# A change to a kernel

A Trainium2 kernel in raw Bass. Each change is traced through the code before it is run; then its result is given, and at the end why.

## The inputs

From the reference program:

~~~python
D_MODEL = 1024
BATCH = 1
SEQ = 1024
DEPTH = 1
GRID_W = 64
CTX_LEN = 256
N_HEADS = 8
N_KV_HEADS = 2
HEAD_DIM = 64
GROUP = N_HEADS // N_KV_HEADS
ATTN_W = N_HEADS * HEAD_DIM
KV_W = N_KV_HEADS * HEAD_DIM
WINDOW = 128
BLOCK = 128
HYENA_W = D_MODEL // 2
HYENA_ORDER = 2
FILTER_BANDS = 16
FILTER_EMB = 1 + 2 * FILTER_BANDS
FILTER_HIDDEN = 64
DECAY_TARGET = 1e-2
FAST_DECAY_PCT = 0.3
SLOW_DECAY_PCT = 1.5
ROPE_BASE = 10000.0
AXIS_ROT = HEAD_DIM // 2
N_EXPERTS = 16
EC_CAPACITY = 2
D_FF = 2048
N_BRANCHES = 2
EPS = 1e-6
NEG = -1e30
OFF_Q = 3 * HYENA_W
OFF_K = OFF_Q + ATTN_W
OFF_V = OFF_K + KV_W
OFF_G = OFF_V + KV_W
IN_W = OFF_G + N_BRANCHES * D_MODEL
kernel_name = 'hybrid_hyena_swa_ec_dit_layer'
~~~

The reference program's inputs, by name, type and shape:

~~~text
x: float32 [1, 1024, 1024]
c: float32 [1, 1024]
ctx: float32 [1, 256, 1024]
c_ctx: float32 [1024]
ada_w: float32 [1, 1024, 6144]
ada_b: float32 [1, 6144]
norm1: float32 [1, 1024]
norm2: float32 [1, 1024]
w_in: float32 [1, 1024, 4352]
conv_w: float32 [1, 3, 1536]
conv_b: float32 [1, 1536]
filt_w1: float32 [1, 33, 64]
filt_b1: float32 [1, 64]
filt_w2: float32 [1, 64, 64]
filt_b2: float32 [1, 64]
filt_w3: float32 [1, 64, 64]
filt_b3: float32 [1, 64]
filt_freq: float32 [1, 64]
filt_out: float32 [1, 64, 2048]
hyena_bias: float32 [1, 2, 512]
q_norm: float32 [1, 64]
k_norm: float32 [1, 64]
attn_sink: float32 [1, 8]
w_branch_a: float32 [1, 512, 1024]
w_branch_b: float32 [1, 512, 1024]
w_out: float32 [1, 1024, 1024]
router: float32 [1, 1024, 16]
w_gate: float32 [1, 16, 1024, 2048]
w_up: float32 [1, 16, 1024, 2048]
w_down: float32 [1, 16, 2048, 1024]
~~~

## The kernel

This version passes the check below. Parts that the changes do not touch are left out, as marked.

~~~python
from contextlib import ExitStack
import numpy as np
import concourse.bass as bass
from concourse import mybir
P = 128
D = 1024
L = 1024
LC = 256
KD = D // P
NT = L // P
NTC = LC // P
NTA = NT + NTC
LA = L + LC
HY = 512
NCH = HY // P
HC = HY // 2
ORD = 2
LQ = L // 4
# ... lines 19 to 21 left out
HD = 64
# ... lines 23 to 26 left out
CAP = 2 * L // NE
# ... lines 28 to 30 left out
EMB = 1 + 2 * BANDS
FH = 64
# ... lines 33 to 37 left out
H2 = 2 * FH
NEG = -1e30
GRID_W = 64
NG = NH + NKV
GRP = NH // NKV
ROT = HD // 2
# ... lines 44 to 54 left out
G_UNITS = 2 * D // UW
UNITS = QKV_UNITS + HY_UNITS + G_UNITS
FH2 = FF // D
HU = 4
# ... lines 59 to 70 left out
def shape_constants():
    f = np.float32
    t = np.linspace(0.0, 1.0, L, dtype=f)[:, None]
    w = (f(2.0 * np.pi) * np.arange(L, dtype=f)[:, None] / f(L)).astype(f)
    fr = np.linspace(1e-4, BANDS - 1, BANDS, dtype=f)[None, :]
    feat = np.concatenate([t, np.cos((fr * w).astype(f)), -np.sin((fr * w).astype(f))], axis=-1).astype(f)
# ... lines 77 to 79 left out
    order = np.concatenate([np.arange(q, L, 4) for q in range(4)])
    row = np.repeat(np.arange(L // GRID_W, dtype=f), GRID_W)
    col = np.tile(np.arange(GRID_W, dtype=f), L // GRID_W)
    inv = (f(10000.0) ** (-np.arange(0, ROT, 2, dtype=f) / f(ROT))).astype(f)
    ang = np.concatenate([row[:, None] * inv, col[:, None] * inv], axis=-1).astype(f)
    fq = np.pi * (2 * np.arange(LQ)[None, :] + 1) / (2 * L)
# ... lines 86 to 93 left out
    return {
        "sel": sel.reshape(NH, -1),
        "feat": np.ascontiguousarray(feat[order].T),
        "decay": np.ascontiguousarray((decay[order] / f(L)).reshape(NT, P, HY).transpose(1, 0, 2).reshape(P, -1)),
# ... lines 98 to 102 left out
def build(nc, A, out):
    root = ExitStack()
    with root:
        taken = []
        def sem(name):
            taken.append(nc.alloc_semaphore(name=name))
            return taken[-1]
# ... lines 110 to 114 left out
            def sb(name, shape, dt=F32):
                return stack.enter_context(nc.sbuf_tensor(name, shape, dt))
# ... lines 117 to 120 left out
        sb, _ = scope(root)
        g["z_dram"] = nc.dram_tensor("z_dram", [OFF_Q, L], F32).ap()
        g["gate_dram"] = nc.dram_tensor("gate_dram", [2 * D, L], F32).ap()
        g["yb_dram"] = nc.dram_tensor("yb_dram", [NH * HD, L], F32).ap()
        g["mb_dram"] = nc.dram_tensor("mb_dram", [D, L // 2], F32).ap()
        g["xn2_dram"] = nc.dram_tensor("xn2_dram", [L, D], F32).ap()
        g["ident"] = sb("ident", [P, P])
        g["ones"] = sb("ones", [P, P])
        g["cols1"] = sb("cols1", [P, 80])
# ... lines 130 to 132 left out
        g["g1row"] = sb("g1row", [P, D])
        g["g2row"] = sb("g2row", [P, D])
        right, filters = ExitStack(), ExitStack()
        g["hid"] = right.enter_context(nc.sbuf_tensor("hid", [H2, L // 2], F32, side="right"))
        with ExitStack() as s12:
            sb12, _ = scope(s12)
            g["qkv"] = sb12("qkv", [P, NTA, QKV])
            g["sil"] = sb12("sil", [P, 2, KD])
            with ExitStack() as s:
                sbh, _ = scope(s)
                with ExitStack() as below:
                    g["ada"] = scope(below)[0]("ada", [P, 2 * D // 512, KD, 512])
# ... lines 145 to 147 left out
            g["tf"] = right.enter_context(nc.sbuf_tensor("dft_in", [P, 10, FC, LQ], F32, side="right"))
# ... lines 149 to 152 left out
        with ExitStack() as s:
            sby, _ = scope(s)
            with ExitStack() as below:
                sbw, _ = scope(below)
                g["wo_hi"], g["wo_lo"] = (sbw(n, [P, KD, D], F32R) for n in ("wo_hi", "wo_lo"))
            g["ya"] = sby("ya", [P, NCH, L])
            with ExitStack() as below:
                sbw, _ = scope(below)
                g["yb"], g["wa"], g["wb"] = (sbw(n, [P, NCH, D]) for n in ("yb_in", "w_a", "w_b"))
            hyena(g, right, filters)
            g["late"] = root.enter_context(nc.sbuf_tensor("late", [P, L], F32, side="right"))
            g["affT"] = g["late"][0:AFF, 0:L // 2]
            with ExitStack() as below:
                g["mT_hi"], g["mT_lo"] = (below.enter_context(nc.sbuf_tensor(n, [P, KD, L], F32R, side="right"))
                                          for n in ("mT_hi", "mT_lo"))
            g["ring"] = root.enter_context(nc.sbuf_tensor("ring", [P, RAW, 2048], F32, side="right"))
# ... lines 169 to 180 left out
def front(g):
    nc, sem, A = g["nc"], g["sem"], g["A"]
    ident, ones, cols1, cols2, mod = g["ident"], g["ones"], g["cols1"], g["cols2"], g["mod"]
    h_hi, h_lo, sil, qkv = g["h_hi"], g["h_lo"], g["sil"], g["qkv"]
    GROUPS = [(h, k) for h in range(3) for k in range(KD)]
    SECTIONS = 2 * D // 512
# ... lines 187 to 189 left out
    groups += [(2, t, None) for t in range(NTA)]
# ... lines 191 to 201 left out
    with ExitStack() as s:
        sb, ps = g["scope"](s)
        sig = sb("sig", [P, 2 * KD])
        ss, rt, r0, tt = (sb(n, [P, NTA]) for n in ("ss", "rt", "r0", "tt"))
        scale = sb("mod_scale", [P, KD, 2])
        ssq, root, rstd, tmp = (sb(n, [P, NTA, NG]) for n in ("ssq", "q_root", "rstd", "q_tmp"))
        w = sb("w_raw", [P, 2, KD, UW])
        w_hi, w_lo = [sb("w_hi0", [P, KD, UW], F32R)], [sb("w_lo0", [P, KD, UW], F32R)]
        with ExitStack() as below:
# ... lines 211 to 213 left out
            ub = sbb("ub", [P, L + 2])
            work = sbb("work", [P, 4 * NG * ROT])
            zs = sbb("zs", [P, 2, L])
            ada2 = sbb("ada_rest", [P, KD, UW])
            acc = sbb("ada_acc", [P, 2, UW])
            wrow = sbb("wrow", [P, NG, HD])
            cos, sin = sbb("cos", [P, NT, ROT]), sbb("sin", [P, NT, ROT])
            xn = sbb("xn", [P, NG, HD])
# ... lines 222 to 228 stand in the diff
        sq = work[:, 0:NG * HD]
        rope = [work[:, NG * ROT * i:NG * ROT * (i + 1)].rearrange("p (h d) -> p h d", d=ROT) for i in range(4)]
        spare = g["qkv"][:].rearrange("p t n -> p (t n)")
        feat, w1 = spare[0:EMB, 0:L], spare[0:EMB, L:L + 2 * H2].rearrange("e (a h) -> e a h", a=2)
        w2, w3 = (spare[0:H2, 6144 + H2 * i:6144 + H2 * i + H2] for i in range(2))
        vec = spare[0:H2, 6144 + 2 * H2:6144 + 2 * H2 + 4]
# ... lines 235 to 246 stand in the diff
        ada_in = [sem(f"ada_in{i}") for i in range(SECTIONS)]
        x_in = [sem(f"x_in{i}") for i in range(NTA // 2)]
        consts = sem("consts")
        rows_t, cols_ready = sem("rows_t"), sem("cols_ready")
        sig_ready, sil_ready = sem("sig_ready"), sem("sil_ready")
        section_done, section_copied, mod_t = sem("section_done"), sem("section_copied"), sem("mod_t")
        mod_ready = sem("mod_ready")
        ss_ready, root_ready, norm_step, xn_ready = sem("ss_ready"), sem("root_ready"), sem("norm_step"), sem("xn_ready")
        x_t, h_f, h_f_act, hi_ready, lo_ready = sem("x_t"), sem("h_f"), sem("h_f_act"), sem("h_hi_ready"), sem("h_lo_ready")
        def tokens(h):
            return (512 * h, 512) if h < 2 else (L, LC)
# ... lines 258 to 268 left out
        ADA = 4 * D // UW
# ... lines 270 to 274 left out
        with nc.Block() as block:
            @block.sync
            def _(sp):
                at = 0
                for name, n in (("ada_b", 48), ("norm1", 8), ("norm2", 8), ("c", 8)):
                    sp.dma_start(rows1[at:at + n, :], A[name].rearrange("o (j p) -> (o j) p", p=P)).then_inc(rows_in, 16)
                    at += n
                sp.dma_start(rows1[at:at + 8, :], A["c_ctx"].rearrange("(j p) -> j p", p=P)).then_inc(rows_in, 16)
# ... lines 283 to 303 stand in the diff
                    c = unit_column(u)
                    sp.dma_start(w[:, u % 2], A["w_in"][0][:, c:c + UW].rearrange("(k p) n -> p k n", p=P))\
                      .then_inc(w_in[u % 2], 16)
                load(0)
                load(1)
# ... lines 309 to 315 left out
                for u in range(UNITS):
                    if 3 <= u + 2 < UNITS:
                        load(u + 2)
                    for m in ada_parts(u):
                        if m:
                            sp.wait_ge(acc_ready, m)
                        c = 2 * D + UW * m
                        sp.dma_start(ada2[:], A["ada_w"][0][:, c:c + UW].rearrange("(k p) n -> p k n", p=P))\
# ... lines 324 to 332 left out
            def _(pool):
                pool.memset(ident[:], 0.0).then_inc(consts, 1)
                pool.memset(ones[:], 1.0).then_inc(consts, 1)
                pool.wait_ge(consts, 2)
                pool.affine_select(out=ident[:], in_=ident[:], compare_op=ALU.not_equal, fill=1.0, base=0,
                                   pattern=[[-1, P]], channel_multiplier=1).then_inc(consts, 1)
                pool.memset(spare[0:H2, L:L + 2 * H2], 0.0).then_inc(f_zero, 1)
                pool.memset(spare[0:H2, 6144:6144 + 2 * H2], 0.0).then_inc(f_zero, 1)
# ... lines 341 to 356 stand in the diff
                        act.wait_ge(group_done, last[u - 2])
                    act.activation(w_hi[u % 2][:], w[:, u % 2], ACT.Copy).then_inc(w_hi_ready, 1)
                def evacuate(i):
                    u, c, h = groups[i]
                    act.wait_ge(group_done, i + 1)
                    src = pz[:, bank(i), :]
                    if u < QKV_UNITS:
                        act.activation(qkv[:, c, UW * u:UW * u + UW], src[:, 0:UW], ACT.Copy).then_inc(evacuated, 1)
                    elif u < QKV_UNITS + HY_UNITS:
# ... lines 366 to 368 left out
                        act.activation(ub[:, 1 + 512 * h:513 + 512 * h], src, ACT.Copy).then_inc(evacuated, 1)
                    else:
# ... lines 371 to 375 left out
                        act.activation(gs[:, n % 2, 512 * h:512 * h + 512], src, ACT.Sigmoid).then_inc(evacuated, 1)
# ... lines 377 to 380 left out
                def sine(layer):
                    act.wait_ge(f_step, 6 * (layer + 1))
                    act.activation(hid[:], un, ACT.Sin).then_inc(sin_ready, 1)
                for t in range(NTA):
                    act.wait_ge(x_in[t // 2], 16)
# ... lines 386 to 398 stand in the diff
                for i, (h, k) in enumerate(GROUPS):
                    a, n = tokens(h)
                    if i % 2:
                        v = int(h == 2)
                        act.wait_ge(x_t, i + 1)
                        if i >= 3:
                            act.wait_ge(lo_ready, i - 2)
                        act.activation(hf[:, i % 3, :n], p_x[:, i % 3, :n], ACT.Identity, bias=mod[:, k, v:v + 1],
# ... lines 407 to 410 left out
                    act.activation(h_hi[:, k, a:a + n], hf[:, i % 3, :n], ACT.Copy).then_inc(hi_ready, 1)
# ... lines 412 to 434 left out
            def _(dve):
                dve.wait_ge(rows_t, 1)
                dve.tensor_copy(cols1[:], p_rows[:, 0:80]).then_inc(cols_ready, 1)
                dve.tensor_copy(cols2[:], p_rows[:, 80:136]).then_inc(cols_ready, 1)
                dve.wait_ge(sig_ready, 1)
                dve.wait_ge(cols_ready, 2)
                dve.tensor_tensor(sil[:].rearrange("p s k -> p (s k)"), cols1[:, 64:80], sig[:], ALU.mult)\
                   .then_inc(sil_ready, 1)
                def weights_low(u):
                    dve.wait_ge(w_hi_ready, u + 1)
                    dve.tensor_tensor(w_lo[u % 2][:], w[:, u % 2], w_hi[u % 2][:].bitcast(F32), ALU.subtract)\
                       .then_inc(w_lo_ready, 1)
                def filter_layer(layer):
                    at = 6 * layer
                    dve.wait_ge(fz_ready, layer + 1)
                    if layer:
                        dve.wait_ge(sin_ready, layer)
                    dve.tensor_scalar(un, p_f[:], vec[:, layer:layer + 1], vec[:, 3:4], ALU.add, ALU.mult)\
                       .then_inc(f_step, 1)
                    dve.wait_ge(f_step, at + 1)
                    dve.tensor_scalar(kn, un, 1.0 / TWO_PI, MAGIC, ALU.mult, ALU.add).then_inc(f_step, 1)
                    dve.wait_ge(f_step, at + 2)
                    dve.tensor_scalar(kn, kn, -MAGIC, None, ALU.add).then_inc(f_step, 1)
                    dve.wait_ge(f_step, at + 3)
                    dve.scalar_tensor_tensor(out=un, in0=kn, scalar=-PI_HI, in1=un, op0=ALU.mult, op1=ALU.add)\
                       .then_inc(f_step, 1)
                    dve.wait_ge(f_step, at + 4)
                    dve.scalar_tensor_tensor(out=un, in0=kn, scalar=-PI_LO, in1=un, op0=ALU.mult, op1=ALU.add)\
# ... lines 463 to 477 stand in the diff
                dve.wait_ge(mod_ready, 2)
                for v in range(2):
                    dve.scalar_tensor_tensor(out=scale[:, :, v], in0=mod[:, 8:16, v], scalar=1.0,
                                             in1=cols1[:, 48:56], op0=ALU.add, op1=ALU.mult).then_inc(mod_ready, 1)
                dve.wait_ge(mod_ready, 4)
                def modulate(i):
# ... lines 484 to 488 left out
                    dve.tensor_scalar(hf[:, i % 3, :n], p_x[:, i % 3, :n], scale[:, k, v:v + 1], mod[:, k, v:v + 1],
                                      ALU.mult, ALU.add).then_inc(h_f, 1)
                def low_part(i):
# ... lines 492 to 494 left out
                    dve.tensor_tensor(h_lo[:, k, a:a + n], hf[:, i % 3, :n], h_hi[:, k, a:a + n].bitcast(F32),
                                      ALU.subtract).then_inc(lo_ready, 1)
                for i in range(len(GROUPS)):
                    if i % 2 == 0:
# ... lines 499 to 504 stand in the diff
                        weights_low(1)
                low_part(len(GROUPS) - 1)
                def ada_part(m):
                    dve.wait_ge(ada2_in, 16 * (m + 1))
# ... lines 509 to 511 left out
                    dve.tensor_scalar(a, ada2[:, 0, :], sil[:, 0, 0:1], None, ALU.mult).then_inc(acc_step, 1)
                    for k in range(1, KD):
                        dve.wait_ge(acc_step, (KD - 1) * m + k)
                        dve.scalar_tensor_tensor(out=a, in0=ada2[:, k, :], scalar=sil[:, 0, k:k + 1], in1=a,
                                                 op0=ALU.mult, op1=ALU.add)\
                           .then_inc(acc_step if k < KD - 1 else acc_ready, 1)
                def head_squares(i):
                    a = 0 if i < NT else NH
                    w_ = (NG - a) * HD
                    src = qkv[:, i, HD * a:HD * NG]
                    if i:
                        dve.wait_ge(ssq_ready, i + 1)
                    dve.tensor_tensor(sq[:, 0:w_], src, src, ALU.mult).then_inc(sq_ready, 1)
# ... lines 525 to 528 left out
                def norm_heads(i):
# ... lines 530 to 550 left out
                    s_ = sin[:, i, :].unsqueeze(1).broadcast_to([P, NG, ROT])
                    even, odd = xn[:, :, 0:HD:2], xn[:, :, 1:HD:2]
                    for r, a, b in zip(rope, (even, odd, even, odd), (c, s_, s_, c)):
# ... lines 554 to 558 left out
                def gate_rows():
                    dve.wait_ge(sums_done, ADA)
                    dve.tensor_tensor(mod[:, 16:48, 0], p_mod[:, 0:32], cols1[:, 16:48], ALU.add).then_inc(mod2_ready, 1)
                    dve.wait_ge(mod2_ready, 1)
                    dve.scalar_tensor_tensor(out=g["A2"][:], in0=mod[:, 32:40, 0], scalar=1.0, in1=cols1[:, 56:64],
# ... lines 564 to 568 left out
                    for q in range(4):
# ... lines 570 to 572 left out
                        dve.tensor_tensor(diag[:, q % 2], ident[:].unsqueeze(1).broadcast_to([P, 4, P]),
# ... lines 574 to 581 left out
                for u in range(UNITS):
                    if 2 <= u + 1 < UNITS:
                        weights_low(u + 1)
# ... lines 585 to 589 left out
                    if u == QKV_UNITS:
                        dve.wait_ge(small_in, 16 * (NG + 2))
                        dve.wait_ge(evacuated, first[QKV_UNITS])
                        for i in range(NTA):
                            head_squares(i)
                        dve.wait_ge(ssq_ready, NTA + 1)
# ... lines 596 to 598 left out
                    if QKV_UNITS < u <= QKV_UNITS + NTA:
# ... lines 600 to 602 left out
                    for c in range(2):
# ... lines 604 to 612 left out
                        dve.tensor_scalar(t1, b[:, 1:L + 1], cols2[:, 12 + n:13 + n], cols2[:, 36 + n:37 + n],
                                          ALU.mult, ALU.add).then_inc(conv_step, 1)
                        dve.wait_ge(conv_step, 2 * n + 1)
                        dve.scalar_tensor_tensor(out=t1, in0=b[:, 0:L], scalar=cols2[:, n:n + 1], in1=t1,
                                                 op0=ALU.mult, op1=ALU.add).then_inc(conv_step, 1)
                        dve.wait_ge(conv_step, 2 * n + 2)
                        dve.scalar_tensor_tensor(out=zs[:, n % 2, :], in0=b[:, 2:L + 2], scalar=cols2[:, 24 + n:25 + n],
# ... lines 620 to 623 left out
            def _(pe):
                def column_sums(m):
                    pe.wait_ge(acc_ready, m + 1)
                    for c in range(2):
                        mm = pe.matmul(p_mod[:, 2 * m + c:2 * m + c + 1], acc[:, m % 2, P * c:P * c + P], ones[:, 0:1],
                                       start=True, stop=True)
                    mm.then_inc(sums_done, 1)
                def project(i):
# ... lines 632 to 641 left out
                    for k in range(KD):
                        if h is None:
                            mm = three(pe, pz[:, bank(i), 0:UW], h_hi[:, k, P * c:P * c + P], h_lo[:, k, P * c:P * c + P],
                                       hi[:, k, :], lo[:, k, :], k == 0, k == KD - 1)
                        else:
                            mm = three(pe, pz[:, bank(i), :], hi[:, k, P * c:P * c + P], lo[:, k, P * c:P * c + P],
# ... lines 648 to 657 left out
                            pe.wait_ge(g_copied, q)
                        pe.matmul(p_g[:], ones[:], diag[:, q % 2].rearrange("p k n -> p (k n)"), start=True, stop=True)\
                          .then_inc(g_done, 1)
                pe.wait_ge(consts, 3)
                pe.wait_ge(rows_in, 80)
# ... lines 663 to 689 stand in the diff
                        pe.matmul(p_f[:], w3, hid[:], start=True, stop=True).then_inc(fz_ready, 1)
                    if i >= 3:
                        pe.wait_ge(h_f_act if (i - 3) % 2 else h_f, (i - 3) // 2 + 1)
                    tiles = range(4 * h, min(4 * h + 4, NTA))
                    pe.wait_ge(xn_ready, tiles[-1] + 1)
                    for n, t in enumerate(tiles):
                        mm = pe.transpose(p_x[:, i % 3, P * n:P * n + P], x[:, t, P * k:P * k + P], ident[:])
# ... lines 697 to 713 left out
def attention(g):
    nc, sem, A = g["nc"], g["sem"], g["A"]
    ident, qkv = g["ident"], g["qkv"]
    U = NT * NH
    SC = HD ** -0.5
    with ExitStack() as s:
        sb, ps = g["scope"](s)
# ... lines 721 to 753 left out
        def rows(kv):
            return slice(HD * kv, HD * kv + HD)
# ... lines 756 to 762 left out
        with nc.Block() as block:
            @block.sync
            def _(sp):
# ... lines 766 to 768 left out
                for h in range(2):
                    sp.dma_start(fout[FH * h:FH * h + FH].rearrange("h a b c -> h (a b c)"), A["filt_out"][0])\
# ... lines 771 to 800 left out
            def _(act):
                def q_high(n, bank):
# ... lines 803 to 805 left out
                    for kv in range(NKV):
                        ins = act.activation(qS[rows(kv), n % 3, kv].rearrange("p j t -> p (j t)"), bank[rows(kv), :],
                                             ACT.Copy)
                    ins.then_inc(qk_hi, 1)
                def k_high(job, src):
                    a, b = KEYS[job]
                    act.wait_ge(qk_turned, job)
                    for kv in range(NKV):
                        ins = act.activation(kS[rows(kv), kv, a:b], src[rows(kv), 0:b - a], ACT.Copy)
                    ins.then_inc(qk_hi, 1)
                def k_beside(job):
                    a, b = KEYS[job]
                    act.wait_ge(qk_hi, job)
                    for kv in range(NKV):
                        ins = act.activation(kS[rows(1 - kv), kv, a:b], kS[rows(kv), kv, a:b].bitcast(F32), ACT.Copy)
# ... lines 821 to 824 left out
                def context_copy(u):
# ... lines 826 to 830 left out
                    act.activation(pT[:, n % 2, kv, 3:5, j, :], p_c[:, 0:LC].rearrange("p (c t) -> p c t", t=P), ACT.Copy)\
# ... lines 832 to 835 left out
                def output_copy(n):
# ... lines 837 to 839 left out
                    act.activation(o_raw[:], p_o[:], ACT.Copy).then_inc(o_copied, 1)
# ... lines 841 to 864 left out
            def _(dve):
                def q_low(n, bank):
                    dve.wait_ge(qk_hi, q_job(n))
                    for kv in range(NKV):
                        ins = dve.tensor_tensor(qS[rows(1 - kv), n % 3, kv].rearrange("p j t -> p (j t)"), bank[rows(kv), :],
                                                qS[rows(kv), n % 3, kv].rearrange("p j t -> p (j t)").bitcast(F32),
                                                ALU.subtract)
                    ins.then_inc(qk_lo, 1)
                def k_low(job, src):
                    a, b = KEYS[job]
                    dve.wait_ge(qk_hi, job)
                    for kv in range(NKV):
                        ins = dve.tensor_tensor(k_lo[rows(kv), kv, a:b], src[rows(kv), 0:b - a],
                                                kS[rows(kv), kv, a:b].bitcast(F32), ALU.subtract)
# ... lines 879 to 921 left out
                for kv in range(NKV):
                    dve.tensor_scalar(k_lo[rows(1 - kv), kv], g["ones"][rows(1 - kv), 0:1].to_broadcast([HD, LA]), 0.0, None,
# ... lines 924 to 954 left out
            def _(pe):
                def turn_q(n, bank):
                    for j in range(GRP):
                        mm = pe.transpose(bank[:, P * j:P * j + P], qkv[:, n, P * j:P * j + P], ident[:])
                    mm.then_inc(qk_turned, 1)
                def turn_k(tiles, bank):
                    for i, t in enumerate(tiles):
                        mm = pe.transpose(bank[:, P * i:P * i + P], qkv[:, t, HD * NH:HD * NG], ident[:])
# ... lines 963 to 967 left out
                def scores(u):
# ... lines 969 to 972 left out
                    keys = slice(LC + P * b[0], LC + P * b[-1] + P)
# ... lines 974 to 986 left out
                def turn_probs(u):
# ... lines 988 to 991 left out
                    for i in range(c):
                        mm = pe.transpose(p_w[:, P * i:P * i + P], probs[:, u % 3, P * i:P * i + P], ident[:])
# ... lines 994 to 996 left out
                    for i in range(NTC):
                        at = P * (c + i)
                        mm = pe.transpose(p_c[:, P * i:P * i + P], probs[:, u % 3, at:at + P], ident[:])
# ... lines 1000 to 1020 left out
                def turn_r(n):
# ... lines 1022 to 1025 left out
                    pe.transpose(p_q[0:NH, 0:P], r[:, n % 2], ident[:]).then_inc(r_turned, 1)
# ... lines 1027 to 1068 left out
        mm = pe.matmul(out, table[:, h, P * c:P * c + P], x[:, h], start=first and h == 0, stop=last and h == FC - 1)
    return mm
def spectra(g, KS, ti):
    nc, sem, A = g["nc"], g["sem"], g["A"]
    hid, fpm, decay, tf, ya = g["hid"], g["fpm"], g["decay"], g["tf"], g["ya"]
    SETS = 2 * ORD
    with ExitStack() as s:
        sb, ps = g["scope"](s)
# ... lines 1077 to 1079 left out
        half = sb("k_half", [P, 2, 2, 2, HC])
# ... lines 1081 to 1093 left out
        with nc.Block() as block:
# ... lines 1095 to 1108 left out
            def _(pe):
                def filters(i):
                    o, ch = i // 2, HC * (i % 2)
                    for q in range(2):
# ... lines 1113 to 1115 left out
                        for h in range(FC):
                            at = 2 * P * q + P * h
                            for half_ in range(2):
                                rows = slice(FH * half_, FH * half_ + FH)
                                b = pj[:, (n + half_) % 4, h].rearrange("p (z n) -> p z n", z=2)
                                mm = pe.matmul(b, hid[rows, at:at + P], fpm[rows, o, :, ch:ch + HC], start=True, stop=True)
# ... lines 1122 to 1152 left out
            def _(act):
                for i in range(SETS):
                    for c in range(FC):
# ... lines 1156 to 1159 left out
                        act.activation(cp[:, k % 2].rearrange("p z n -> p (z n)"), pj[:, n % 4, 0], ACT.Copy)\
                           .then_inc(cp_ready, 1)
            @block.vector
            def _(dve):
                def filters(i):
# ... lines 1165 to 1167 left out
                    for q in Q:
# ... lines 1169 to 1174 left out
                        if q == 0:
# ... lines 1176 to 1180 left out
                            dve.scalar_tensor_tensor(out=row0[:], in0=bias[:, i % 2], scalar=2.0 / L, in1=row0[:],
# ... lines 1182 to 1188 left out
                def spectrum(i):
                    for c in range(FC):
# ... lines 1191 to 1196 left out
                        dve.tensor_tensor(half[:, k % 2, 0], cp[:, k % 2], other, ALU.add).then_inc(half_ready, 1)
                        dve.tensor_tensor(half[:, k % 2, 1], cp[:, k % 2], other, ALU.subtract).then_inc(freed, 1)
# ... lines 1199 to 1204 left out
                        dve.tensor_tensor(k4[:, 0], half[:, k % 2], odd, ALU.add).then_inc(ks_ready, 1)
                        dve.tensor_tensor(k4[:, 1], half[:, k % 2], odd, ALU.subtract).then_inc(freed, 1)
# ... lines 1207 to 1214 left out
def convolve(g, KS, ti):
    nc, sem, A = g["nc"], g["sem"], g["A"]
    ident, ya, tf = g["ident"], g["ya"], g["tf"]
    SETS = 2 * ORD
    N = SETS * FC
    with ExitStack() as s:
        sb, ps = g["scope"](s)
# ... lines 1222 to 1226 left out
        gate = sb("gate_in", [P, 2, L])
# ... lines 1228 to 1245 left out
        with nc.Block() as block:
            @block.sync
            def _(sp):
# ... lines 1249 to 1258 left out
                def load_merge_input(i, tile, src):
                    sp.wait_ge(spec_ready, 2 * FC * (i + 1))
                    sp.dma_start(tile[:], src.rearrange("(c p) n -> p c n", p=P)).then_inc(g["merge_in"], 16)
# ... lines 1262 to 1278 left out
            def _(pe):
                def turn(i):
                    if i >= 2:
                        pe.wait_ge(gated, 2 * (i - 1))
                    for par in range(2):
                        for q2 in range(2):
# ... lines 1285 to 1287 left out
                            for h in range(FC):
                                for j in range(2):
                                    at = 4 * P * h + 2 * q2 + par
                                    to = HC * h + P * j
                                    mm = pe.transpose(pj[:, n % 2, to:to + P],
                                                      ya[:, 2 * (i % 2) + j, at:at + 4 * P - 3:4], ident[:])
# ... lines 1294 to 1359 left out
            def _(act):
                def turned(i):
                    for par in range(2):
                        for q2 in range(2):
                            n = first_bank("turn", i) + 2 * par + q2
                            act.wait_ge(filled, n + 1)
                            act.activation(ut[:, i % 2, par, q2].rearrange("p h n -> p (h n)"), pj[:, n % 2], ACT.Copy)\
                               .then_inc(emptied, 1)
                def transformed(k):
                    for odd in range(2):
                        for bank in range(2):
# ... lines 1371 to 1374 left out
                            act.activation(cp[:, odd, bank], pj[:, n % 2], ACT.Copy).then_inc(emptied, 1)
                def branch(j):
# ... lines 1377 to 1379 left out
                    act.activation(staged[:], p_b[:, j % 2], ACT.Copy).then_inc(branch_read, 1)
# ... lines 1381 to 1404 left out
            def _(dve):
                half = wa[:].rearrange("p o (a z) n -> p o a z n", z=2)
                uv = wb[:].rearrange("p u (g z) n -> p u g z n", z=2)
                steps = 0
                def spectral(k):
# ... lines 1410 to 1412 left out
                    for odd in range(2):
                        dve.wait_ge(emptied, first_bank("forward", k) + 2 * odd + 2)
                        one, other = (cp[:, odd, bank].rearrange("p (z n) -> p z n", z=2) for bank in range(2))
                        dve.tensor_tensor(half[:, odd, 0], one, other, ALU.add).then_inc(step, 1)
                        if odd:
                            dve.tensor_tensor(half[:, 1, 1, 1], one[:, 0], other[:, 0], ALU.subtract).then_inc(step, 1)
                            dve.tensor_tensor(half[:, 1, 1, 0], one[:, 1], other[:, 1], ALU.subtract).then_inc(x_read, 1)
                        else:
                            dve.tensor_tensor(half[:, 0, 1], one, other, ALU.subtract).then_inc(x_read, 1)
# ... lines 1422 to 1427 left out
                    dve.tensor_tensor(x4[:, 0], half[:, 0], half[:, 1], ALU.add).then_inc(step, 1)
                    dve.tensor_tensor(x4[:, 1], half[:, 0], half[:, 1], ALU.subtract).then_inc(step, 1)
# ... lines 1430 to 1451 left out
                def gating(i):
                    dve.wait_ge(b_done, FC * (i + 1))
                    s_ = i % 2
                    dve.wait_ge(gate_in, 16 * (i + 1))
                    for j in range(2):
                        dve.tensor_tensor(ya[:, 2 * s_ + j, :].rearrange("p (n q) -> p n q", q=4),
# ... lines 1458 to 1465 left out
def merge(g):
    nc, sem, A = g["nc"], g["sem"], g["A"]
    ident, mod, A2, ring = g["ident"], g["mod"], g["A2"], g["ring"]
    ya, yb, wa, wb = g["ya"], g["yb"], g["wa"], g["wb"]
    mT_hi, mT_lo, wo_hi, wo_lo = g["mT_hi"], g["mT_lo"], g["wo_hi"], g["wo_lo"]
    wo = ring[:, 0:4].rearrange("p s n -> p (s n)").rearrange("p (k n) -> p k n", n=D)
    XB = 2
    with ExitStack() as s:
        sb, ps = g["scope"](s)
        sb("merge_inputs", [P, 3, NCH, D])
        x_new = sb("x_new", [P, XB, D])
        step = sb("m_step", [P, D])
        mb = step[:].rearrange("p (b n) -> p b n", b=2)
        xn = sb("x_normed", [P, 2, D])
# ... lines 1480 to 1482 left out
        junk = g["late"]
# ... lines 1484 to 1497 left out
        v_step, rt_ready, xn_ready = sem("v2_step"), sem("rt2_ready"), sem("xn2_ready")
# ... lines 1499 to 1515 left out
        def half(n):
            return slice(512 * n, 512 * n + 512)
        logit_bank = pj[:, 3, 0, 0:NT * NE].rearrange("p (t e) -> p t e", e=NE)
        with nc.Block() as block:
            @block.sync
            def _(sp):
                for i in range(M):
# ... lines 1523 to 1525 left out
                    sp.dma_start(gates[:, i % 2], g["gate_dram"][:, half(h)]
# ... lines 1527 to 1532 left out
                for t in range(NT):
                    if t >= XB:
                        sp.wait_ge(x_stored[t % XB], 16 * (t // XB))
                        sp.wait_ge(xn_ready, t - XB + 1)
# ... lines 1537 to 1547 left out
                sp.dma_start(g["out"][0, L - P:L, :], x_new[:, (NT - 1) % XB, :]).then_inc(x_stored[(NT - 1) % XB], 16)
# ... lines 1549 to 1553 left out
            def _(pe):
                def project(t, n):
# ... lines 1556 to 1561 left out
                    for k in range(KD):
                        at = slice(P * t, P * t + P)
                        mm = three(pe, pj[:, t % 2, n], mT_hi[:, k, at], mT_lo[:, k, at],
                                   wo_hi[:, k, half(n)], wo_lo[:, k, half(n)], k == 0, k == KD - 1)
                    return mm
                pe.wait_ge(g["merge_in"], 48)
                for kind, t in jobs:
# ... lines 1569 to 1585 left out
                    elif kind == "h":
                        pe.wait_ge(xn_ready, t + 1)
# ... lines 1588 to 1607 left out
            def _(act):
                def out_high(k, n):
                    act.activation(wo_hi[:, k, half(n)], wo[:, k, half(n)], ACT.Copy).then_inc(wo_high, 1)
                for i in range(M):
# ... lines 1612 to 1617 left out
                    act.activation(mT_hi[:, j, half(h)], ta[:, i % 2], ACT.Copy).then_inc(mt_hi, 1)
# ... lines 1619 to 1621 left out
                for t in range(NT):
# ... lines 1623 to 1625 left out
                    act.activation(junk[:], x_new[:, t % XB, :], ACT.Square, accum_out=ss[:, t:t + 1]).then_inc(sq_ready, 1)
                    act.wait_ge(v_step, 6 * t + 1)
                    act.activation(rt[:, t:t + 1], ss[:, t:t + 1], ACT.Sqrt).then_inc(rt_ready, 1)
                    act.wait_ge(xn_ready, t + 1)
# ... lines 1630 to 1638 left out
            def _(dve):
# ... lines 1640 to 1673 left out
                def new_rows(t):
# ... lines 1675 to 1684 left out
                    dve.tensor_scalar(ss[:, c], ss[:, c], 1.0 / D, EPS, ALU.mult, ALU.add).then_inc(v_step, 1)
# ... lines 1686 to 1690 left out
                    dve.tensor_scalar(xn[:, t % 2, :], xt, rs[:, c], None, ALU.mult).then_inc(xn_ready, 1)
# ... lines 1692 to 1725 left out
def load_unit(sp, g, e, i):
    if i < GU:
        c, q = divmod(i, 2 * HU)
        w = g["A"]["w_gate"] if q < HU else g["A"]["w_up"]
        rows, columns = slice(256 * (q % HU), 256 * (q % HU) + 256), slice(D * c, D * c + D)
    else:
        j = i - GU
        w, rows, columns = g["A"]["w_down"], slice(256 * j, 256 * j + 256), slice(0, D)
    src = w[0][bass.ds(e, 1), rows, columns].rearrange("e (k p) n -> p (e k) n", p=P)
    sp.dma_start(g["ring"][:, i % RAW].rearrange("p (k n) -> p k n", k=2), src).then_inc(g["raw_in"][i % RAW], 16)
def choice(g):
    nc, sem = g["nc"], g["sem"]
    aff, ident = g["affT"], g["ident"]
    R = CAP // 8
    with ExitStack() as s:
        sb, ps = g["scope"](s)
# ... lines 1742 to 1750 left out
        with nc.Block() as block:
# ... lines 1752 to 1785 left out
            def _(pe):
                pe.wait_ge(as_float, 1)
                pe.transpose(p_c[:, 0, 0:AFF], vals[:], ident[0:AFF, 0:AFF])
                pe.transpose(p_c[:, 0, 256:256 + AFF], idx_f[:], ident[0:AFF, 0:AFF]).then_inc(turned, 1)
# ... lines 1790 to 1793 left out
def experts(g):
    nc, sem, A = g["nc"], g["sem"], g["A"]
    ident, A2, mod, g2row = g["ident"], g["A2"], g["mod"], g["g2row"]
    idx, gate, ring, raw_in = g["idx"], g["gate"], g["ring"], g["raw_in"]
    with ExitStack() as s:
        sb, ps = g["scope"](s)
# ... lines 1800 to 1823 left out
        with nc.Block() as block:
# ... lines 1825 to 1863 left out
            def _(act):
                def high_part(e, i, before=None):
# ... lines 1866 to 1868 left out
                    act.activation(r_hi[:, i % PARTS], ring[:, i % RAW], ACT.Copy).then_inc(hi_ready, 1)
                def turn_x(e, q, n, bank):
# ... lines 1871 to 1876 left out
                    act.activation(x_hi[:, 4 * q:4 * q + 4, :], xf[:, q], ACT.Copy).then_inc(turn_hi, 1)
                def body(e, first, last):
                    for i in range(EU):
# ... lines 1880 to 1887 left out
                        if i in TURN_AT:
# ... lines 1889 to 1894 left out
                            act.activation(a_hi[:, 4 * q:4 * q + 4, :].rearrange("p k m -> p (k m)"), p_t[:, q % 2],
                                           ACT.Copy).then_inc(turn_hi, 1)
# ... lines 1897 to 1902 left out
            def _(dve):
# ... lines 1904 to 1915 left out
                def body(e, first, last):
                    for i in range(EU):
# ... lines 1918 to 1946 left out
                        if i == EU - 1:
                            dve.wait_ge(gate_ready, e + 1)
                            for h in range(2) if last else (slice(0, D),):
                                half = slice(512 * h, 512 * h + 512) if last else h
# ... lines 1951 to 2036 left out
def kernel(**inputs):
# ... lines 2038 to 2042 left out
    A = {n[3:]: nc.dram_tensor(n, a.shape, mybir.dt.from_np(a.dtype), kind="ExternalInput").ap()
# ... lines 2044 to 2048 left out
~~~

## The check

Each version is built for the chip and then run in the instruction-level simulator with its race detector on. The run must end, and the outputs must be finite and agree with the reference within bounds. A version can fail by a data race, a semaphore race, a deadlock, NaN or inf, wrong values, a read of memory that it has not written, or a refusal by the build. The simulator fills memory that was never written with NaN and refuses most reads of bytes that still belong to an earlier tile. The race detector takes semaphore waits and drains, with what follows from them, as order. Queue order serves between TensorE's matmuls and transposes, except in the row-tile case below; on another engine it does not order a compute instruction's write after an earlier compute instruction's read, whatever the distance. It also counts as data races, when nothing orders them, two engines on one PSUM bank and 32-partition quadrant, reads included; two matmuls from different row tiles of one tiling mode into one bank and quadrant; and two Pool instructions in which different Q7 cores both read or both write the same 16 partitions, the cores being counted from each operand's start partition. A wait on an engine's compute instruction covers its earlier compute instructions. Most reads of SBUF or PSUM bytes last written under another tensor's name are refused, padding included.

## Change 1, to the kernel above

~~~diff
--- before.py
+++ after.py
@@ -222,7 +222,7 @@
         x = sb("x_in", [P, NTA, D])
         hf = sb("hf", [P, 3, 512])
         rows1, rows2 = sb("rows1", [80, P]), sb("rows2", [56, P])
-        sb("rest", [P, 1024])
+        junk = sb("junk", [P, D])[:]
         t1 = work[:, 0:L]
         gs = zs
         diag = work[:, 0:D].rearrange("p (b k n) -> p b k n", b=2, k=4)
@@ -235,12 +235,11 @@
         mod_rows = spare[0:2, 3072:3072 + 512 * SECTIONS].rearrange("o (s n) -> o s n", n=512)
         ada = g["ada"]
         un, kn, hid = spare[0:H2, 5120:5632], spare[0:H2, 5632:6144], g["hid"]
-        junk = hf[:].rearrange("p a n -> p (a n)")[:, 0:D]
         p_rows = ps("p_rows", [P, 512])
         p_f = p_g = p_rows
         p_mod = ps("p_mod", [P, 512])
         pz = ps("p_z", [P, BANKS, 512])
-        p_sec, p_x = pz[:, 0:2], pz[:, 3:6]
+        p_sec, p_x = pz[:, 0:3], pz[:, 3:6]
         rows_in, rows2_in = sem("rows_in"), sem("rows2_in")
         f_zero, f_in = sem("f_zero"), sem("f_in")
         fz_ready, f_step, sin_ready = sem("fz_ready"), sem("f_step"), sem("sin_ready")
@@ -283,21 +282,26 @@
                 sp.dma_start(rows2[0:36, :], A["conv_w"].rearrange("o r (j p) -> (o r j) p", p=P)).then_inc(rows2_in, 16)
                 sp.dma_start(rows2[36:48, :], A["conv_b"].rearrange("o (j p) -> (o j) p", p=P)).then_inc(rows2_in, 16)
                 sp.dma_start(rows2[48:56, :], A["hyena_bias"].rearrange("o r (j p) -> (o r j) p", p=P)).then_inc(rows2_in, 16)
-                def load_section(i):
-                    sp.dma_start(ada[:, i], A["ada_w"][0][:, 512 * i:512 * i + 512].rearrange("(k p) n -> p k n", p=P))\
-                      .then_inc(ada_in[i], 16)
+                def load_section(i, half):
+                    rows = slice(D // 2 * half, D // 2 * half + D // 2)
+                    src = A["ada_w"][0][rows, 512 * i:512 * i + 512].rearrange("(k p) n -> p k n", p=P)
+                    sp.dma_start(ada[:, i, KD // 2 * half:KD // 2 * half + KD // 2], src).then_inc(ada_in[i], 16)
                 def load_x(i):
                     src = A["x"][0, 2 * P * i:2 * P * i + 2 * P, :] if 2 * i < NT else A["ctx"][0]
                     sp.dma_start(x[:, 2 * i:2 * i + 2, :], src.rearrange("(t p) d -> p t d", p=P)).then_inc(x_in[i], 16)
-                load_section(0)
+                load_section(0, 0)
+                load_section(0, 1)
                 load_x(0)
-                load_section(1)
+                load_section(1, 0)
+                load_section(1, 1)
                 load_x(1)
                 load_x(2)
-                load_section(2)
+                load_section(2, 0)
                 load_x(3)
+                load_section(2, 1)
                 load_x(4)
-                load_section(3)
+                load_section(3, 0)
+                load_section(3, 1)
                 def load(u):
                     if u >= 2:
                         sp.wait_ge(w_lo_ready, u - 1)
@@ -341,16 +345,17 @@
             @block.scalar
             def _(act):
                 act.dma_start(feat, A["feat"]).then_inc(f_in, 16)
+                act.wait_ge(f_zero, 2)
+                for h in range(2):
+                    act.dma_start(w1[:, h, FH * h:FH * h + FH], A["filt_w1"][0]).then_inc(f_in, 16)
+                act.wait_ge(cols_ready, 1)
+                act.activation(sig[:], cols1[:, 64:80], ACT.Sigmoid).then_inc(sig_ready, 1)
                 for i, n in enumerate(("filt_b1", "filt_b2", "filt_b3", "filt_freq")):
                     for h in range(2):
                         act.dma_start(vec[FH * h:FH * h + FH, i:i + 1], A[n].rearrange("o h -> h o")).then_inc(f_in, 16)
-                act.wait_ge(f_zero, 2)
                 for h in range(2):
-                    act.dma_start(w1[:, h, FH * h:FH * h + FH], A["filt_w1"][0]).then_inc(f_in, 16)
                     for t, n in ((w2, "filt_w2"), (w3, "filt_w3")):
                         act.dma_start(t[FH * h:FH * h + FH, FH * h:FH * h + FH], A[n][0]).then_inc(f_in, 16)
-                act.wait_ge(cols_ready, 1)
-                act.activation(sig[:], cols1[:, 64:80], ACT.Sigmoid).then_inc(sig_ready, 1)
                 def high_part(u):
                     act.wait_ge(w_in[u % 2], 16 * (u // 2 + 1))
                     if u >= 2:
@@ -386,13 +391,10 @@
                     if t:
                         act.wait_ge(ss_ready, t)
                     act.activation(junk, x[:, t, :], ACT.Square, accum_out=ss[:, t:t + 1]).then_inc(ss_ready, 1)
-                    if t == 3:
+                    if t == 5:
                         sine(0)
                 act.wait_ge(norm_step, 1)
                 act.activation(rt[:], ss[:], ACT.Sqrt).then_inc(root_ready, 1)
-                for s_ in range(SECTIONS):
-                    act.wait_ge(section_done, s_ + 1)
-                    act.activation(mod_rows[:, s_, :], p_sec[0:2, s_ % 2, :], ACT.Copy).then_inc(section_copied, 1)
                 sine(1)
                 high_part(0)
                 act.wait_ge(mod_ready, 4)
@@ -463,15 +465,24 @@
                        .then_inc(f_step, 1)
                     dve.wait_ge(f_step, at + 5)
                     dve.tensor_scalar(un, un, 3.1415925, -3.1415925, ALU.min, ALU.max).then_inc(f_step, 1)
+                def copy_section(s_):
+                    dve.wait_ge(section_done, s_ + 1)
+                    dve.tensor_copy(mod_rows[:, s_, :], p_sec[0:2, s_ % 3, :]).then_inc(section_copied, 1)
+                def norm_tokens(a, b):
+                    for t in range(a, b):
+                        dve.tensor_scalar(x[:, t, :], x[:, t, :], r0[:, t:t + 1], None, ALU.mult).then_inc(xn_ready, 1)
+                copy_section(0)
+                copy_section(1)
                 dve.wait_ge(f_in, 16 * 15)
                 filter_layer(0)
+                filter_layer(1)
+                copy_section(2)
                 dve.wait_ge(ss_ready, NTA)
                 dve.tensor_scalar(ss[:], ss[:], 1.0 / D, EPS, ALU.mult, ALU.add).then_inc(norm_step, 1)
                 inverse_root(dve, root_ready, norm_step, 1, ss[:], rt[:], r0[:], tt[:])
-                for t in range(NTA):
-                    dve.tensor_scalar(x[:, t, :], x[:, t, :], r0[:, t:t + 1], None, ALU.mult).then_inc(xn_ready, 1)
-                filter_layer(1)
-                weights_low(0)
+                norm_tokens(0, 5)
+                copy_section(3)
+                norm_tokens(5, 7)
                 dve.wait_ge(mod_t, 1)
                 for v in range(2):
                     dve.tensor_tensor(mod[:, 0:16, v], p_mod[:, v:32:2], cols1[:, 0:16], ALU.add).then_inc(mod_ready, 1)
@@ -499,6 +510,10 @@
                         modulate(i)
                     if i:
                         low_part(i - 1)
+                    if i == 2:
+                        norm_tokens(7, NTA)
+                    if i == 6:
+                        weights_low(0)
                     if i == 8:
                         filter_layer(2)
                     if i == 12:
@@ -663,27 +678,32 @@
                 pe.wait_ge(rows2_in, 48)
                 pe.transpose(p_rows[:, 0:80], rows1[:], ident[0:80, 0:80])
                 pe.transpose(p_rows[:, 80:136], rows2[:], ident[0:56, 0:56]).then_inc(rows_t, 1)
-                pe.wait_ge(f_in, 16 * 15)
-                pe.wait_ge(cols_ready, 2)
-                pe.matmul(p_f[:], w1[:, 0, :], feat[:, 0:512], start=True, stop=False)
-                pe.matmul(p_f[:], w1[:, 1, :], feat[:, 512:L], start=False, stop=True).then_inc(fz_ready, 1)
+                def turn_section(s_):
+                    pe.wait_ge(section_copied, s_ + 1)
+                    for c in range(4 * s_, 4 * s_ + 4):
+                        mm = pe.transpose(p_mod[:, 2 * c:2 * c + 2], mod_rows[:, s_, P * (c % 4):P * (c % 4) + P],
+                                          ident[0:2, 0:2])
+                    return mm
                 pe.wait_ge(sil_ready, 1)
                 for s_ in range(SECTIONS):
                     if s_ == 2:
+                        pe.wait_ge(f_in, 16 * 15)
+                        pe.wait_ge(cols_ready, 2)
+                        pe.matmul(p_f[:], w1[:, 0, :], feat[:, 0:512], start=True, stop=False)
+                        pe.matmul(p_f[:], w1[:, 1, :], feat[:, 512:L], start=False, stop=True).then_inc(fz_ready, 1)
+                    if s_ == 3:
                         pe.wait_ge(sin_ready, 1)
                         pe.matmul(p_f[:], w2, hid[:], start=True, stop=True).then_inc(fz_ready, 1)
-                    pe.wait_ge(ada_in[s_], 16)
-                    if s_ >= 2:
-                        pe.wait_ge(section_copied, s_ - 1)
+                        pe.wait_ge(section_copied, 1)
                     for k in range(KD):
-                        mm = pe.matmul(p_sec[0:2, s_ % 2, :], sil[:, :, k], ada[:, s_, k, :],
+                        if k % (KD // 2) == 0:
+                            pe.wait_ge(ada_in[s_], 16 * (1 + k // (KD // 2)))
+                        mm = pe.matmul(p_sec[0:2, s_ % 3, :], sil[:, :, k], ada[:, s_, k, :],
                                        start=k == 0, stop=k == KD - 1)
                     mm.then_inc(section_done, 1)
-                pe.wait_ge(section_copied, SECTIONS)
-                for c in range(4 * SECTIONS):
-                    mm = pe.transpose(p_mod[:, 2 * c:2 * c + 2], mod_rows[:, c // 4, P * (c % 4):P * (c % 4) + P],
-                                      ident[0:2, 0:2])
-                mm.then_inc(mod_t, 1)
+                    if s_:
+                        turn_section(s_ - 1)
+                turn_section(SECTIONS - 1).then_inc(mod_t, 1)
                 for i, (h, k) in enumerate(GROUPS):
                     if i == 6:
                         pe.wait_ge(sin_ready, 2)
~~~

### Trace

1. The hunks, in order.
 - `junk` becomes its own tensor in place of `rest`. Both are 1024 fp32 per partition.
 - The alias of `junk` inside `hf` goes, and `p_sec` grows to `pz[:, 0:3]`.
 - sync: each `ada` section becomes two DMAs of 4 k-slices each, both on `ada_in[i]`, with the order of the x loads changed around them.
 - scalar start: w1 DMAs and `sig` come before the vec, w2 and w3 DMAs.
 - scalar: `sine(0)` moves to t == 5, and the section copies leave.
 - vector: `copy_section`, `norm_tokens` and `filter_layer(1)` are rearranged.
 - vector group loop: `norm_tokens(7, NTA)` comes at i == 2 and `weights_low(0)` at i == 6.
 - tensor: sections use bank s_ % 3, waits are per half, and transposes are spread over the sections.

2. `junk`: 4096 bytes replace 4096 bytes, so space is unchanged. Only ACT writes it, and each Square after the first has `act.wait_ge(ss_ready, t)`, which orders the repeated writes. Nobody reads it. The `hf` bytes now see their first write in the group loop, before `low_part` reads them.

3. Scalar DMAs: the count on `f_in` is 1 feat + 2 w1 + 8 vec + 4 w2/w3 = 15, and both waits ask for `16 * 15` = 240, the total. No part count is waited on. `f_zero` 2 precedes w1, w2 and w3. The vec columns start at 6144 + 256 = 6400, beyond the second memset, which ends at 6400. Does `sig` block anything? It needs `cols_ready` 1, which DVE gives after `rows_t`. PE reaches `rows_t` before any wait on `f_in`, so no cycle arises there.

4. Do the engines wait in a circle over sections? PE runs section 0 (bank 0), then section 1 (bank 1), then `turn_section(0)`, which needs `section_copied` 1. DVE meanwhile runs `copy_section(0)` and `copy_section(1)`, needing `section_done` 1 and 2. At s_ = 2 PE waits for `f_in` 240 and `cols_ready` 2 and issues layer 0, then section 2 in bank 2, then turns section 1 (`section_copied` 2). DVE runs `filter_layer(0)`, giving `f_step` 6. ACT reaches `sine(0)` after t = 5, needing `x_in[0]` to `x_in[2]` and its own `ss_ready`. At s_ = 3 PE gets `sin_ready` 1, issues layer 1, then section 3 in bank 0 after `section_copied` 1. DVE's `filter_layer(1)` gets `fz_ready` 2, then `copy_section(2)` has `section_done` 3 already. After the norm statistics it copies section 3, and PE turns 2 and 3 for `mod_t`. The chain completes.

5. Buffers in that chain: `mod_rows` is columns 3072 to 5120, while `un` starts at 5120. They are disjoint. The layer 1 matmul rewrites `p_f` only after `sin_ready` 1, which implies `f_step` 6, so DVE's read of layer 0 is over. `sine(1)` rewrites `hid` after `f_step` 12, which follows `fz_ready` 2, hence PE's read of `hid`. `filter_layer(1)` rewrites `un` after `sin_ready` 1. Bank 0's reuse is covered by `pe.wait_ge(section_copied, 1)`. Bank 2 is outside `p_x` (3 to 5), and section 2's copy is waited for by `turn_section(2)` before `mod_t`. The copy is a legal fp32 PSUM read on the Vector engine, on partitions 0 to 1.

6. Norm order: the in-place writes on `x` follow `ss_ready` NTA, so ACT's reads are done. The scheduling inside `inverse_root` is left out, but the call still directly precedes the norm. In groups, h = 0 uses tiles 0 to 3 (`xn_ready` 4) and h = 1 starts at i = 8 needing 8. The DVE trip i = 2 calls `norm_tokens(7, NTA)`, and its own `modulate(2)` needs transposes of tiles 0 to 3 only. It gives `xn_ready` 8 and then 10. No deadlock. `weights_low(0)` at i == 6 needs `w_hi_ready` 1, given by `high_part(0)` before ACT's group loop. The sync queue's next load waits on `w_lo_ready`, later but reachable.

7. Now the halves. On sync, `load_section(0, 0)` and `load_section(0, 1)` are issued with nothing between them, both ending `.then_inc(ada_in[i], 16)`. PE at k = 0 executes `pe.wait_ge(ada_in[s_], 16 * (1 + k // (KD // 2)))`, that is 16, and at k = 4 it asks for 32. What proves that the 16 come from half 0? Each DMA runs on up to 16 SDMA engines that finish independently and each posts +1. The Trainium skill's page "DMA: Bandwidth & Descriptors" warns that two DMAs in flight sharing one semaphore can fill each other's count, and that completion is not FIFO per issuing engine.

8. With numbers for section 0: half 0 covers k = 0..3, half 1 covers k = 4..7. Ten increments of half 0 plus six of half 1 make 16, and PE would read `ada[:, 0, 0, :]` with some engines' partitions not landed. The same queue does not order them. Does another wait order half 1 after half 0? Sync executes no wait between them, and PE's earlier waits (`consts`, `rows_in`, `rows2_in`, `sil_ready`) say nothing about `ada_in[0]`. The question stays open at this point.

9. The other sections: section 1 has the same adjacent pair. Section 2 has `load_x(3)` between its halves, but that is just another DMA issue, not a wait. Section 3 is adjacent. All four waits of 16 can be met by increments of either half. The waits of 32 are totals and are sound. By contrast, the printed `rows_in` (80), `rows2_in` (48), `f_in` (240) and `merge_in` (48) waits ask for full totals, and `x_in[i]` has one DMA each.

10. Weighing: the part count on `ada_in[s_]` is the only open fault. It exists for every schedule in which both halves are outstanding, and nothing in the code prevents that. It is a wait that different increments can satisfy, and the unordered read of the first half is its consequence. The finite values may well come out right in the simulator if DMAs land in order, but the race detector should object to the semaphore first. Deadlock, space and PSUM banks closed above. The forecast is a semaphore race at PE's first wait on `ada_in[0]`, with a data race on `ada` as the second possibility.

Verdict before the run: it fails with a semaphore race (chance of passing: 10 in 100).

### Result

The version failed with a semaphore race.

~~~text
SemaphoreRace: PE (I-1392) waits for semaphore $107 ada_in0 >= 16, which can be met by SP (I-60) (incremented it to 16) and also by SP (I-61) (incremented it to 32): on hardware the wait may pass after either.
~~~

## Trying a fix

Steps 7 to 9 found it: PE (I-1392) waits for `ada_in0` >= 16, while SP (I-60) is half 0's DMA and SP (I-61) half 1's. A repair must give each half its own count; eight semaphores do so for all four sections and keep the split loads.

~~~diff
--- before.py
+++ after.py
@@ -244,5 +244,5 @@
         f_zero, f_in = sem("f_zero"), sem("f_in")
         fz_ready, f_step, sin_ready = sem("fz_ready"), sem("f_step"), sem("sin_ready")
-        ada_in = [sem(f"ada_in{i}") for i in range(SECTIONS)]
+        ada_in = [sem(f"ada_in{i}") for i in range(2 * SECTIONS)]
         x_in = [sem(f"x_in{i}") for i in range(NTA // 2)]
         consts = sem("consts")
@@ -286,5 +286,5 @@
                     rows = slice(D // 2 * half, D // 2 * half + D // 2)
                     src = A["ada_w"][0][rows, 512 * i:512 * i + 512].rearrange("(k p) n -> p k n", p=P)
-                    sp.dma_start(ada[:, i, KD // 2 * half:KD // 2 * half + KD // 2], src).then_inc(ada_in[i], 16)
+                    sp.dma_start(ada[:, i, KD // 2 * half:KD // 2 * half + KD // 2], src).then_inc(ada_in[2 * i + half], 16)
                 def load_x(i):
                     src = A["x"][0, 2 * P * i:2 * P * i + 2 * P, :] if 2 * i < NT else A["ctx"][0]
@@ -698,5 +698,5 @@
                     for k in range(KD):
                         if k % (KD // 2) == 0:
-                            pe.wait_ge(ada_in[s_], 16 * (1 + k // (KD // 2)))
+                            pe.wait_ge(ada_in[2 * s_ + k // (KD // 2)], 16)
                         mm = pe.matmul(p_sec[0:2, s_ % 3, :], sil[:, :, k], ada[:, s_, k, :],
                                        start=k == 0, stop=k == KD - 1)
~~~

Each semaphore now receives one DMA's 16, so a wait for 16 at k = 0 or k = 4 names exactly the half that PE reads next. The cost is four more semaphores, and the failing one was number 107, so room is likely. Order, space and banks stay as they were. The remaining risk is a second fault in the rearranged engines that the first one hid, or a left-out line that rests on the old count. Chance of passing: 86 in 100.

The patched version passed the check.

The run confirms the patch on the simulator: the message is gone and no second fault appeared; the patched version was not run on a chip. The patch cures the fault at all four sections, and keeps the split loads and their overlap. It costs four semaphores. The try's "must give each half its own count" is too strong: waiting for 32 before k = 0 would also serve, at the price of that overlap.

## Why change 1 failed

The deciding rule comes from the Trainium skill's page "DMA: Bandwidth & Descriptors": a wait for part of the count that two DMAs in flight share does not tell which one has landed.

Before the change each section had one DMA on its own semaphore, so a wait for 16 was a wait for the total.

A chip could be harmed: by that page, a matmul could read stale slices of `ada` (not run).

The trace in hindsight. The forecast was right. Step 7 decided it by asking which DMA supplies the 16, and step 8 found no wait that orders the halves. Its split of ten plus six does make 16.

Recounted: `f_in` has 1 + 2 + 8 + 4 = 15 DMAs, so 240 is its total; `mod_rows` ends at 3072 + 2048 = 5120; `vec` starts at 6400.

Step 6 leans on the left-out body of `inverse_root`. The deadlock and bank questions of steps 4 to 6 gain support from the patched version, which differs from the failing one only in these semaphores. Step 10's remark that values may come out right is a guess. The data race on `ada` that it names second would have the same source; the check reports none in the patched version.

To carry over. When one DMA is split in two and the consumer waits for a part of their shared semaphore's count, check that the second DMA is issued only after the first has completed, or that each has its own semaphore. On a shared semaphore with both in flight, only the full total proves that either has landed.
